# A change to a kernel

A Trainium2 kernel in Tile. Each change is traced through the code before it is run; then its result is given, and at the end why.

## The inputs

From the reference program:

~~~python
D_MODEL = 2048
BATCH = 1
SEQ = 512
DEPTH = 1
CHUNK = 64
N_META = 16
D_RWKV = 1024
RWKV_HEAD = 64
N_RWKV_HEADS = D_RWKV // RWKV_HEAD
D_DECAY_LORA = 64
D_AAA_LORA = 64
D_CONV = 1024
CONV_GROUP = 64
CONV_WIDTH = 3
RMS_EPS = 1e-6
LNX_EPS = 64e-5
RW_COLS = 4 * D_RWKV + D_DECAY_LORA + D_AAA_LORA
CV_COLS = 4 * D_CONV
IN_COLS = RW_COLS + CV_COLS
D_MIX = D_RWKV + D_CONV
kernel_name = "hymba_rwkv7_shortconv_block"
_drawn_inputs = setup_inputs
def setup_inputs(seed: int = 0) -> dict:
    key = jax.random.key(seed)
    ks = jax.random.split(key, 20)
    f32 = jnp.float32
    x = jax.random.normal(ks[0], (BATCH, SEQ, D_MODEL), f32)
    meta_tokens = jax.random.normal(ks[1], (N_META, D_MODEL), f32)
    norm_in_g = 1.0 + 0.05 * jax.random.normal(ks[2], (DEPTH, D_MODEL), f32)
    w_in = jax.random.normal(ks[3], (DEPTH, D_MODEL, IN_COLS), f32) * D_MODEL ** -0.5
    mu_shift = jax.random.uniform(ks[4], (DEPTH, RW_COLS), f32)
    w0 = jax.random.uniform(ks[5], (DEPTH, D_RWKV), f32, minval=-6.0, maxval=1.0)
    w_lora_up = jax.random.normal(ks[6], (DEPTH, D_DECAY_LORA, D_RWKV), f32) * D_DECAY_LORA ** -0.5
    a0 = 0.1 * jax.random.normal(ks[7], (DEPTH, D_RWKV), f32)
    a_lora_up = jax.random.normal(ks[8], (DEPTH, D_AAA_LORA, D_RWKV), f32) * D_AAA_LORA ** -0.5
    k_k = 0.85 + 0.05 * jax.random.normal(ks[9], (DEPTH, D_RWKV), f32)
    k_a = 1.0 + 0.05 * jax.random.normal(ks[10], (DEPTH, D_RWKV), f32)
    r_k = 0.1 * jax.random.normal(ks[11], (DEPTH, N_RWKV_HEADS, RWKV_HEAD), f32)
    lnx_g = 1.0 + 0.05 * jax.random.normal(ks[12], (DEPTH, D_RWKV), f32)
    lnx_b = 0.01 * jax.random.normal(ks[13], (DEPTH, D_RWKV), f32)
    conv_w = jax.random.normal(ks[14], (DEPTH, CONV_WIDTH, D_CONV), f32) * CONV_WIDTH ** -0.5
    w_out = jax.random.normal(ks[15], (DEPTH, D_MIX, D_MODEL), f32) * D_MIX ** -0.5
    norm_f_g = 1.0 + 0.05 * jax.random.normal(ks[16], (D_MODEL,), f32)
    return {"x": x, "meta_tokens": meta_tokens, "norm_in_g": norm_in_g, "w_in": w_in,
            "mu_shift": mu_shift, "w0": w0, "w_lora_up": w_lora_up, "a0": a0,
            "a_lora_up": a_lora_up, "k_k": k_k, "k_a": k_a, "r_k": r_k,
            "lnx_g": lnx_g, "lnx_b": lnx_b, "conv_w": conv_w, "w_out": w_out,
            "norm_f_g": norm_f_g}
def setup_inputs(seed=0):
    import zlib
    import numpy as np
    out = dict(_drawn_inputs(seed))
    spreads = {}
    factors = {'w_lora_up': 3.754,
     'a0': 5.063,
     'k_k': 12.272,
     'k_a': 3.761,
     'lnx_g': 3.981,
     'lnx_b': 28.445}
    for name, (base, spread) in spreads.items():
        noise = np.random.default_rng([zlib.crc32(name.encode()), seed]).standard_normal(out[name].shape)
        drawn = base * np.exp(spread * noise) if base else spread * noise
        out[name] = __import__('jax').numpy.asarray(drawn.astype(out[name].dtype))
    for name, factor in factors.items():
        out[name] = (out[name] * factor).astype(out[name].dtype)
    return out
~~~

## The kernel

This version passes the check below. Parts that the changes do not touch are left out, as marked.

~~~python
from contextlib import ExitStack, nullcontext
import numpy as np
import concourse.bass as bass
import concourse.tile as tile
from concourse import mybir
from concourse._compat import with_exitstack
F32 = mybir.dt.float32
F32R = mybir.dt.float32r
I32 = mybir.dt.int32
AF = mybir.ActivationFunctionType
ALU = mybir.AluOpType
AX = mybir.AxisListType
PSUM = bass.MemoryType.PSUM
DRAM = bass.MemoryType.DRAM
P = 128
DM = 2048
KT = DM // P
SEQ = 512
META = 16
L = SEQ + META
CH = 64
NCH = SEQ // CH + 1
LP = NCH * CH
NPAIR = 8
ALPHA = -0.3032653298563167
RMS_EPS = 1e-6
LNX_EPS = 64e-5
C_ID, C_GM, C_BM, C_ON = 0, 128, 384, 512
C_N = 513
# ... lines 30 to 37 stand in the diff
    tr=3200, lev=3000, cp=4200, out=1500, begin=19500, p=2900, u=2900, s=4200, mid=1000, last=3700, mix=2600,
)
AHEAD, WEIGHTS = 6000, 3000
def _constants():
    c = np.zeros((P, C_N), np.float32)
    c[:, C_ID : C_ID + P] = np.eye(P)
    s = np.arange(CH)[:, None]
    t = np.arange(CH)[None, :]
    strict = (s < t).astype(np.float32)
    incl = (s <= t).astype(np.float32)
    u = np.concatenate([-strict, incl], 1)
    v = np.concatenate([strict, incl], 1)
    gm = np.zeros((P, 2, P), np.float32)
    gm[:CH, 0], gm[CH:, 0] = u, v
    gm[:CH, 1], gm[CH:, 1] = v, u
    c[:, C_GM : C_GM + 256] = gm.reshape(P, 256)
    head = (np.arange(P) // CH)[:, None]
    c[:, C_BM : C_BM + P] = head != (np.arange(P) // CH)[None, :]
    c[:, C_ON] = 1.0
    m = np.zeros((P, CH), np.int32)
    q = s // 16
# ... lines 59 to 62 left out
OUT_SHIFT = 40
def shift_of(what, i, part):
    if what == "out":
        return OUT_SHIFT
    if what in ("B", "gc"):
        return 16
    return 32
@with_exitstack
def hymba_kernel(ctx: ExitStack, tc: tile.TileContext, xt, xtok, front, w_in, w_out, pv, lup, cst, msk, gf, out):
    nc = tc.nc
    ctx.enter_context(tc.manual_schedule(engines={mybir.EngineType.PE}))
    cp = ctx.enter_context(tc.tile_pool(name="cp", bufs=1))
    dp = ctx.enter_context(tc.tile_pool(name="dp", bufs=2, space=DRAM))
    wp = ctx.enter_context(tc.tile_pool(name="wp", bufs=3))
    pvt = cp.tile([P, V_N], F32, name="pvt")
    cs = cp.tile([P, C_N], F32, name="cs")
    ms = cp.tile([P, CH], I32, name="ms")
    mhalf = cp.tile([P, 8], F32, name="mhalf")
    nc.gpsimd.memset(mhalf, -0.5)
    ident = cs[:, C_ID : C_ID + P]
    gmask = cs[:, C_GM : C_GM + 256].rearrange("p (h c) -> p h c", h=2)
# ... lines 84 to 89 stand in the diff
        return pvt[:, off + i : off + i + 1]
    def rsqrt(y, v):
        nc.gpsimd.tensor_tensor(out=y, in0=v, in1=mhalf[:, 0 : v.shape[1]], op=ALU.pow)
    stream = []
    plan = [("lora", 0), ("k", 0), ("r", 0), ("B", 0), ("v", 0), ("k", 1), ("r", 1), ("v", 1), ("g", 0), ("g", 1)]
    for j in range(0, NPAIR, 2):
        if j:
            plan += [(what, i) for i in (j, j + 1) for what in ("k", "r", "v")] + [("g", j), ("g", j + 1)]
        plan += [(what, j // 2) for what in ("C", "h", "B", "gc") if j or what != "B"]
    plan += [(what, i) for i in range(4, NPAIR) for what in ("C", "h", "B", "gc")]
    tile_of = {"r": 0, "k": 8, "v": 16, "g": 24, "lora": 32, "B": 33, "C": 41, "h": 49, "gc": 57}
    for what, i in plan:
        m = tile_of[what] + i
        stream += [w_in[m, :, 0:1024], w_in[m, :, 1024:2048]]
    stream[0:8] = [stream[j] for j in (0, 2, 4, 6, 1, 3, 5, 7)]
    N_IN = len(stream)
    stream += [w_out[0, g] for g in range(3)]
    quarters, chain, low = {}, {}, {}
    state = {"next": 0, "step": 0, "banks": []}
    def parts_of(kind, name):
        t = wp.tile([P, 2 * 512 + 64], F32R, tag="hl", name=name, bufs=6)
# ... lines 111 to 116 left out
    def split_w(q, rq, eng):
        what, i, half = kind_of(q // 2)
        hi, lo = parts_of((what, i, half + q % 2), f"w{q}")
        nc.scalar.copy(hi, rq)
        low[q] = eng.tensor_tensor(out=lo, in0=rq, in1=hi.bitcast(F32), op=ALU.subtract).ins
        quarters[q] = (hi, lo)
    def prefetch(upto):
        while state["next"] < min(upto, len(stream) if chain else N_IN):
# ... lines 125 to 127 left out
            with tc.high_priority(offset=WEIGHTS):
# ... lines 129 to 133 left out
    cq = ph2.enter_context(tc.tile_pool(name="cq", bufs=1, side="right", reuse_waits="tile"))
# ... lines 135 to 140 left out
    rsx = cq.tile([P, 2 * META], F32, name="rsx")
    la = cq.tile([P, 2, L], F32R, name="la")
# ... lines 143 to 146 left out
    smask = cq.tile([P, NCH, CH], F32, name="smask")
    pm = ph1.enter_context(tc.tile_pool(name="pm", bufs=4, space=PSUM))
    pz = ph1.enter_context(tc.tile_pool(name="pz", bufs=2, space=PSUM))
    pi = ph1.enter_context(tc.tile_pool(name="pi", bufs=1, space=PSUM))
    scr_x = [dp.tile([SCR], F32, tag=f"sx{b}", name=f"sx{b}", bufs=1) for b in range(2)]
    tp = ph1.enter_context(tc.tile_pool(name="tp", bufs=1))
    def tr(name, dt=F32):
        return cq.tile([P, LP], dt, tag="tr", name=name, bufs=5)
# ... lines 155 to 160 left out
    pwarm = pi.tile([P, 512], F32, tag="ser", name="pwarm")
    for n in range(8):
        nc.tensor.matmul(pwarm[:, n % 4 * P : n % 4 * P + P], cold, cold, start=True, stop=True)
    accd = cq.tile([P, L], F32, tag="k", name="accd")
    raw = {}
    def view(tag, n):
        dims = {
            "v": [P, LP], "vs": [P, NCH, CH], "ar": [P, NCH, 2, CH], "bk": [P, NCH, 3, CH], "g": [P, SEQ],
            "r0": [P, SEQ], "xT0": [P, NCH, CH], "xT1": [P, NCH, CH], "e1": [P, NCH, CH + 1], "bt": [P, 2, NCH - 1, CH],
        }.get(tag, [P, 2, NCH, P])
        t = cq.tile(dims, F32, tag=tag, name=f"in_{tag}", bufs=2 if tag[0:2] == "xT" else 1)
        return bass.AP(tensor=t.tensor, offset=t.offset, ap=[list(t.ap[0]), [1, n]])
# ... lines 173 to 177 left out
    def split_x(kt, cols=slice(0, L)):
# ... lines 179 to 193 left out
    def split_piece(n, a, t):
        hi, lo = quarters[2 * n]
        cols = slice(a, a + t.shape[1])
        nc.scalar.copy(hi[:, cols], t)
# ... lines 198 to 201 left out
    fr = [view("bt", F0), view("r0", 3 * P), view("bk", F1), view("gt0", F2)]
# ... lines 203 to 216 left out
    load_x("vs", 11, 1)
    nc.sync.dma_start(pvt, pv)
    with tc.manual_schedule(engines={mybir.EngineType.DVE, mybir.EngineType.Activation}):
        split_piece(0, 0, fr[0][:, KT : KT + P])
        split_x(0, slice(0, 272))
        split_x(0, slice(272, L))
# ... lines 223 to 278 left out
    nc.scalar.copy(ones, cs[:, C_BM : C_BM + P])
# ... lines 280 to 284 left out
    def copy_meta():
        for o, x, a, b in ((0, xh, META - 2, META), (2, xl, META - 2, META), (4, xh, 0, META - 2), (META + 2, xl, 0, META - 2)):
            nc.scalar.copy(xh[:, :, L + o : L + o + b - a], x[:, :, a:b].bitcast(F32))
    def copy_scale():
        for o, a, b in ((0, META - 2, META), (2, META - 2, META), (4, 0, META - 2), (META + 2, 0, META - 2)):
            nc.scalar.copy(rsx[:, o : o + b - a], rs[:, a:b])
        nc.scalar.copy(rst, rsx[:, 0:4])
# ... lines 292 to 305 left out
    def steps(ps, ranges, k4, q, ks=range(4), rs_=range(2)):
        hi, lo = quarters[q]
        for r, (a, b) in enumerate(ranges):
            if r not in rs_:
                continue
            for k in ks:
                kt = 4 * k4 + k
                w = slice(k * P, (k + 1) * P)
# ... lines 314 to 338 left out
    def scaled(ranges, ps, dst, base):
        if len(ranges) == 2 and ps[0].shape[1] == SEQ // 2:
            n = ps[1].shape[1] - SEQ // 2
            e = (tp if n == 4 else cq).tile([P, n], F32, tag=f"ex{n}", name="ex", bufs=2)
# ... lines 343 to 355 left out
        for (a, b), p in zip(ranges, ps):
# ... lines 357 to 381 left out
    def use_lora(ps):
# ... lines 383 to 388 left out
        for j, t in enumerate((th, al)):
            nc.scalar.copy(la[0:64, j], t)
# ... lines 391 to 394 left out
    def use(what, i, ps):
        if what == "lora":
            use_lora(ps)
        elif what in ("k", "v"):
            t = cq.tile([P, LP], F32, tag=what, name=f"{what}{i}")
# ... lines 400 to 402 left out
        elif what in ("r", "g"):
            t = cq.tile([P, SEQ], F32, tag=f"r{i % 2}" if what == "r" else "g", name=f"{what}{i}")
            shift_real(ps, tile_of[what] + i, f"{what}{i}", t)
            if what == "g":
                gate(t, f"r{i}")
                later(14000, lambda: nc.sync.dma_start(gated[i], t))
            got[what, i] = t
        elif what == "C":
# ... lines 411 to 413 left out
        elif what == "h":
# ... lines 415 to 430 left out
        elif what == "B":
# ... lines 432 to 436 left out
        else:
# ... lines 438 to 444 left out
            if o is cv:
                later(9000, lambda: nc.sync.dma_start(mixd[8 + i], cv))
# ... lines 447 to 449 left out
    def token_scale_sums():
        pss = pi.tile([P, 8], F32, tag="misc", name="pss")
# ... lines 452 to 460 left out
        yb = cq.tile([P, 5, P], F32, tag="gt0", name="yb")
        nc.gpsimd.tensor_copy(yb, var[:, 1, 0:5].unsqueeze(2).to_broadcast([P, 5, P]))
        return yb
    def token_scale(yb, part):
        prs = pi.tile([P, 512], F32, tag="misc", name="prs")
        if part == 0:
# ... lines 467 to 474 left out
    def mains():
# ... lines 476 to 478 left out
        pd = [pi.tile([P, SEQ], F32, tag="ser", name="ps_B0")]
        four = ((pa, FULL), (pb, FULL), (pc, TAIL), (pd, REAL))
        for k in range(4):
            for n, (ps, rg) in enumerate(four):
                if k == n == 0:
                    hi, lo = quarters[0]
                    for ww, xx, first in ((hi, xh, True), (lo, xh, False), (hi, xl, False)):
                        for p, (a, b) in zip(ps, rg):
# ... lines 487 to 490 left out
        for k4 in range(1, 4):
            for n, (ps, rg) in enumerate(four):
# ... lines 493 to 495 left out
                if (k4, n) == (3, 3):
                    for ks, part in ((range(1), 0), (range(1, 3), 4), (range(3, 4), None)):
                        yield from steps(ps, rg, k4, 2 * h + k4 % 2, ks)
                        if part is not None:
                            token_scale(yb, part)
                        if part == 4:
# ... lines 502 to 522 left out
    def later(ns, fn):
        pending.append((clock[0] + ns, fn))
        pending.sort(key=lambda e: e[0])
# ... lines 526 to 538 left out
    def fill(ns):
        while ns > 0:
            seen = len(ready)
            t = step()
            if t is None:
                return
            ns -= t
            if len(ready) > seen:
                ns += FW["evac"]
# ... lines 548 to 550 left out
    def low_rank(i, j, up, w0, name, pad):
# ... lines 552 to 554 left out
        for a, b in ((0, 272), (272, L)):
# ... lines 556 to 558 left out
            with tc.high_priority(offset=AHEAD):
# ... lines 560 to 564 left out
            fill(FW["lora"])
        return t
    def ahead():
        return tc.high_priority(offset=AHEAD)
    def c3(t):
        return t.rearrange("p (c s) -> p c s", s=CH)
    def lora_up(i):
        raw = cq.tile([P, 2, P], F32, tag="lur", name=f"lur{i}")
        hi = cq.tile([P, 2, P], F32R, tag="luh", name=f"luh{i}")
        lo = cq.tile([P, 2, P], F32R, tag="lul", name=f"lul{i}")
        nc.sync.dma_start(raw, lup[i])
        nc.scalar.copy(hi, raw)
        nc.vector.tensor_tensor(out=lo, in0=raw, in1=hi.bitcast(F32), op=ALU.subtract)
        return hi, lo
    def split(t, name, n):
        hi = tr(f"{name}_h", F32R)[:, 0:n]
        lo = tr(f"{name}_l", F32R)[:, 0:n]
        nc.scalar.copy(hi, t)
        nc.vector.tensor_tensor(out=lo, in0=t, in1=hi.bitcast(F32), op=ALU.subtract)
        return hi, lo
    heads = [(h, slice(64 * h, 64 * h + 64), slice(64 - 64 * h, 128 - 64 * h)) for h in range(2)]
    place = [(i % 2) * 4 + i // 2 for i in range(NPAIR)]
    dd = keep.tile([P, NCH, NPAIR], F32, name="dd")
    def spot(i, row, rows_n, c0, cn, step, o, n):
        d = opd[i]
        return bass.AP(
            tensor=d.tensor, offset=d.offset + (c0 * P + row) * OPW + o, ap=[[OPW, rows_n], [step * P * OPW, cn], [1, n]]
        )
    def stash(i, src, o, n, row=0, rows_n=P, c0=0, cn=NCH, step=1):
# ... lines 594 to 597 left out
    def stash_later(ns, *a):
        later(ns, lambda: stash(*a))
    def second_level(z):
        return [t[:, 256:512].rearrange("p (q k s) -> p q k s", q=2, s=32) for t in z]
    def prepare(i):
# ... lines 603 to 605 left out
        ar = cq.tile([P, NCH, 2, CH], F32, tag="ar", name=f"ar{i}")
        bk = cq.tile([P, NCH, 3, CH], F32, tag="bk", name=f"bk{i}")
        e1 = cq.tile([P, NCH, CH + 1], F32, tag="e1", name=f"e1{i}")
        up = lora_up(i)
        fill(FW["start"] if i else 6700)
# ... lines 611 to 621 left out
        nc.vector.scalar_tensor_tensor(
            out=bk[:, :, 0], in0=c3(k), scalar=hv[:, 2, i : i + 1], in1=c3(te), op0=ALU.mult, op1=ALU.mult
        )
        nc.scalar.copy(bk[64:128, :, 2], bk[64:128, :, 0])
# ... lines 626 to 632 left out
        nc.vector.tensor_tensor(out=bk[:, :, 1], in0=c3(ta), in1=c3(e2), op=ALU.mult)
        nc.gpsimd.tensor_copy(dd[:, :, place[i]], e1[:, :, CH])
# ... lines 635 to 637 left out
        nc.vector.tensor_tensor(
            out=ar[:, 1:NCH, 1], in0=c3(r), in1=e1[:, 1:NCH, 1 : CH + 1], op=ALU.mult
# ... lines 640 to 646 left out
        fill(FW["gram_b" if p else "gram"] + FW["meta"].get(i, 0))
# ... lines 648 to 653 left out
        gt = cq.tile([P, 2, NCH, P], F32, tag=f"gt{p}", name=f"gt{i}")
        nc.gpsimd.memset(gt[:, :, 0, META:P], 0.0)
        def gram(z, c, c0):
            for h, hs, ho in heads:
                nc.tensor.matmul(
                    z[h][:, c - c0],
                    bk[hs, c, h : h + 2, :].rearrange("p a s -> p (a s)"),
                    ar[hs, c].rearrange("p a s -> p (a s)"),
                    start=True, stop=True,
                )
        def gram_meta():
            z = early or next_banks()
            norms = key_norms(z[0][:, 96 : 96 + NS])
            for h, hs, ho in heads:
                nc.tensor.matmul(
                    z[h][:, 0:META],
                    bk[hs, 0, h : h + 2, :].rearrange("p a s -> p (a s)"),
                    ar[hs, 0, 0, 0:META],
# ... lines 672 to 675 left out
            with ahead():
                for h in range(2):
                    nc.vector.tensor_tensor(
                        out=gt[:, h, 0, 0:META], in0=z[h][:, 0:META], in1=gmask[:, h, 0:META], op=ALU.mult
                    )
            with ahead():
                nc.scalar.copy(n2, norms)
# ... lines 683 to 692 left out
        def masked(z, c0, c1):
            with ahead():
                for h in range(2):
                    nc.vector.tensor_tensor(
                        out=gt[:, h, c0:c1],
                        in0=z[h],
                        in1=gmask[:, h].unsqueeze(1).to_broadcast([P, c1 - c0, P]),
                        op=ALU.mult,
                    )
        NS = LP // 4
        n2 = tr(f"n2{i}")[:, 0:NS]
        if late:
            gram_meta()
        za = [pz.tile([P, 4, P], F32, tag="tz", name=f"g{i}_1_{h}") for h in range(2)]
        zc = [pi.tile([P, 4, P], F32, tag=("misc", "ser")[h], name=f"g{i}_5_{h}") for h in range(2)]
        for c in range(1, NCH):
            gram(za if c < 5 else zc, c, (c - 1) // 4 * 4 + 1)
        if not late:
            gram_meta()
        masked(za, 1, 5)
        masked(zc, 5, 9)
        fill(FW["gram2"] - FW["meta"].get(i, 0))
        zb = pi.tile([P, SEQ], F32, tag="ser", name=f"zb{i}")
        nc.tensor.matmul(zb, ones[:, 0:P], rh, start=True, stop=False)
# ... lines 717 to 725 stand in the diff
        def rows(t, h):
            return bass.AP(tensor=t.tensor, offset=t.offset + h * NCH * 4 * BLK, ap=[[CH, CH], [4 * BLK, NCH], [1, CH]])
        def blocks(t):
            return bass.AP(tensor=t.tensor, offset=t.offset, ap=[[BLK, 8 * NCH], [CH, 16], [1, 16]])
        for h in range(2):
            behind(sn[h * LP : (h + 1) * LP].rearrange("(j s) -> j s", s=NS), n2[16 - 16 * h : P : 32])
        for h in range(2):
            behind(rows(sg, h), gt[64 * h : 64 * h + 64, h, :, 0:CH])
        NB = 8 * NCH
# ... lines 735 to 742 stand in the diff
        y = cq.tile([NB, 256], F32, tag="y", name=f"y{i}").rearrange("p (s t) -> p s t", t=16)
        nc.gpsimd.memset(y, 0.0)
        nc.vector.tensor_scalar(out=nd, in0=nd, scalar1=1e-24, scalar2=None, op0=ALU.max)
        nc.vector.reciprocal(nd, nd)
        yf = y.rearrange("p s t -> p (s t)")
        df = d.rearrange("p s t -> p (s t)")
        prod = tr(f"prod{i}")[0:NB, 0:512]
        tt = cq.tile([NB, 64], F32, tag="tt", name=f"tt{i}")
        nc.vector.tensor_copy(yf[:, 0:256:17], nd)
        nc.vector.tensor_tensor(out=tt[:, 0:8], in0=df[:, 1:256:34], in1=nd[:, 0:16:2], op=ALU.mult)
        nc.vector.tensor_tensor(out=yf[:, 1:256:34], in0=tt[:, 0:8], in1=nd[:, 1:16:2], op=ALU.mult)
        def sub(x, r0, c0, dims):
            return bass.AP(tensor=x.tensor, offset=x.offset + r0 * 16 + c0, ap=[list(x.ap[0])] + dims)
        for m in (2, 4, 8):
            for b in range(16 // (2 * m)):
                o = b * 2 * m
                pq = prod[:, : m * m * m].rearrange("p (i j k) -> p i j k", i=m, j=m)
                tq = tt[:, : m * m]
                nc.vector.tensor_tensor(
                    out=pq,
                    in0=sub(d, o, o + m, [[16, m], [0, m], [1, m]]),
# ... lines 764 to 769 left out
                nc.vector.tensor_tensor(
                    out=pq,
                    in0=sub(y, o, o, [[16, m], [0, m], [1, m]]),
                    in1=bass.AP(tensor=tq.tensor, offset=tq.offset, ap=[list(tq.ap[0]), [0, m], [1, m], [m, m]]),
                    op=ALU.mult,
                )
                nc.vector.tensor_reduce(out=sub(y, o, o + m, [[16, m], [1, m]]), in_=pq, op=ALU.add, axis=AX.X)
        xT = cq.tile([P, NCH, CH], F32, tag=f"xT{p}", name=f"xT{i}", bufs=2)
        xo = cq.tile([P, 4, CH], F32, tag=f"xo{p}", name=f"xo{i}", bufs=2)
        def load_inverse():
            for h in range(2):
                nc.sync.dma_start(xT[64 * h : 64 * h + 64], rows(sx, h))
                nc.sync.dma_start(
                    xo[64 - 64 * h : 128 - 64 * h],
                    bass.AP(
                        tensor=sx.tensor, offset=sx.offset + (NCH * 4 * h + 4) * BLK,
                        ap=[[CH, CH], [8 * BLK, 4], [1, CH]],
                    ),
                )
        later((22500 if i == 1 else 20500) if p else 29000, lambda: nc.sync.dma_start(blocks(sx), y))
        later((24500 if i == 1 else 22500) if p else 33000, load_inverse)
# ... lines 791 to 800 stand in the diff
        later(12500, lambda: nc.sync.dma_start(rbd[i], r))
        fill(FW["v"])
        vs = cq.tile([P, NCH, CH], F32, tag="vs", name=f"vs{i}")
# ... lines 804 to 813 stand in the diff
        first = two[0]["i"]
        both = range(2)
        fill(FW["solve"] + FW["more"].get(first, 0))
        run_pending(float("inf"))
        def wide(name):
            return tr(name)[:, 0 : 8 * CH].rearrange("p (q k s) -> p q k s", q=2, s=CH)
        xn = [tr(f"xn{t['i']}") for t in two]
        with ahead():
            for q in both:
                state["turned"] = nc.vector.transpose(
                    xn[q][:, CH:LP], two[q]["xT"][:, 1:NCH].rearrange("p c s -> p (c s)")
                ).ins
        fill(FW["tr"])
        z = [pz.tile([P, 2, 4, CH], F32, tag="tz", name=f"t{first}_{e}") for e in range(2)]
        for q in both:
            for k in range(4):
                for e, c in ((0, 2 * k + 2), (1, 2 * k + 1)):
                    for h, hs, ho in heads:
                        nc.tensor.matmul(
                            z[e][ho if e else hs, q, k], two[q]["gt"][hs, h, c, 0:CH],
                            xn[q][hs, c * CH : (c + 1) * CH], start=True, stop=True,
                        )
        ts_ = [wide(f"ts{first}_{e}") for e in range(2)]
        with ahead():
            for e in range(2):
                nc.scalar.copy(ts_[e], z[e])
        fill(FW["lev"])
        z = [pz.tile([P, 2, 4, CH], F32, tag="tz", name=f"z{first}_{e}") for e in range(2)]
        for q in both:
            xT, xo = two[q]["xT"], two[q]["xo"]
            for k in range(4):
                for h, hs, ho in heads:
                    nc.tensor.matmul(z[0][hs, q, k], ts_[0][hs, q, k], xT[hs, 2 * k + 2], start=True, stop=True)
                for h, hs, ho in heads:
                    nc.tensor.matmul(z[1][hs, q, k], ts_[1][ho, q, k], xo[ho, k], start=True, stop=True)
        quads = [(h, slice(64 * h, 64 * h + 32), slice(64 * h + 32, 64 * h + 64)) for h in range(2)]
        other = [slice(96, 128), slice(32, 64)]
        xm = [cq.tile([P, NCH - 1, 32], F32, tag=f"xm{q}", name=f"xm{two[q]['i']}") for q in both]
        with ahead():
            for q in both:
                xT, xo = two[q]["xT"], two[q]["xo"]
                for e in range(2):
                    nc.vector.copy_predicated(
                        xT[:, 2 - e : NCH : 2], ms.unsqueeze(1).to_broadcast([P, 4, CH]), z[e][:, q]
                    )
                nc.vector.transpose(xm[q], xT[:, 1:NCH, 0:32])
            for q in both:
                xT, xo = two[q]["xT"], two[q]["xo"]
                for h, lo, hi in quads:
                    nc.vector.tensor_copy(xo[other[h], :, 32:CH], xT[hi, 1 : NCH - 1 : 2, 32:CH])
        fill(FW["cp"])
        fill(FW["tr"])
        def level_a(z):
            for q in both:
                for k in range(4):
                    for e, c in ((0, 2 * k + 2), (1, 2 * k + 1)):
                        for h, lo, hi in quads:
                            nc.tensor.matmul(
                                z[e][other[h] if e else hi, q, k], two[q]["gt"][lo, h, c, 32:CH],
# ... lines 873 to 875 left out
        def take_a(z):
            tm_[:] = [cq.tile([P, 2, 4, 32], F32, tag=f"tm{e}", name=f"tm{first}_{e}") for e in both]
            with ahead():
                for e in both:
                    for h, lo, hi in quads:
                        nc.scalar.copy(tm_[e][hi], z[e][hi])
# ... lines 882 to 894 left out
        def take_b(z):
            with ahead():
                for q in both:
                    for e in both:
                        for h, lo, hi in quads:
                            nc.vector.tensor_copy(two[q]["xT"][lo, 2 - e : NCH : 2, 32:CH], z[e][lo, q])
            later(5500, put_inverse)
        def put_inverse():
            for t in two:
                if t["i"] % 2 == 0:
                    stash(t["i"], t["xT"], O_X, CH)
                else:
                    for h, hs, ho in heads:
                        stash(t["i"], t["xT"][hs], O_X, CH, 64 - 64 * h, 64)
        tm_ = []
        if first < NPAIR - 2:
            state["levels"] = [level_a, level_b]
            fill(2 * FW["lev"] - 3000 + FW["out"])
            return
        for level in (level_a, level_b):
            level([pz.tile([P, 2, 4, 32], F32, tag="tz", name=f"{level.__name__}{first}_{e}") for e in both])()
            fill(FW["lev"] if level is level_a else FW["begin"])
    def load_chunk(ch, c, pairs, ops):
        n = OPW if c < NCH - 1 else O_B
        for i in pairs:
# ... lines 920 to 932 stand in the diff
                    for e in range(2):
# ... lines 934 to 942 stand in the diff
            with ahead():
                for e in range(2):
                    nc.scalar.activation(pn[:, e], z[e][:, 0], AF.Copy, scale=-1.0)
            if c and not last:
                load_chunk(ch, c + 1, range(4, NPAIR), ops)
            fill(FW["p"])
            for k in range(4):
                for e in range(2):
                    t = ops[c, 2 * k + e]
# ... lines 952 to 1000 stand in the diff
                with ahead():
                    if c:
                        nc.vector.tensor_tensor(out=new, in0=zs, in1=st, op=ALU.add)
# ... lines 1004 to 1018 stand in the diff
            )
        yq = yt.rearrange("p (j s) -> p j s", s=CH)
        nc.scalar.activation(yq, yc, AF.Square)
        nc.vector.tensor_reduce(out=nv[:, 1], in_=yq, op=ALU.add, axis=AX.X)
        nc.gpsimd.tensor_scalar(
            out=nv[:, 2], in0=nv[:, 1], scalar1=1.0 / CH, scalar2=LNX_EPS, op0=ALU.mult, op1=ALU.add
        )
        rsqrt(nv[:, 3], nv[:, 2])
        nc.vector.tensor_tensor(out=yc, in0=yc, in1=spread(3), op=ALU.mult)
        nc.vector.transpose(yt, yc.rearrange("p j s -> p (j s)"))
        def put():
            for b in range(4):
                nc.sync.dma_start(
                    bass.AP(
                        tensor=yd.tensor,
                        offset=yd.offset + (b // 2) * NPAIR * CH * SEQ + (c - 1) * CH + 32 * (b % 2),
                        ap=[[SEQ, 32], [32 * SEQ, 2 * NPAIR], [1, 32]],
                    ),
                    yt[32 * b : 32 * b + 32].rearrange("p (t s) -> p t s", s=32),
                )
        later(10500, put)
    for i in range(0, NPAIR, 2):
        invert([prepare(i), prepare(i + 1)])
    until("g", NPAIR - 1)
    run_pending(float("inf"))
    ph2.close()
    with tc.tile_pool(name="ch", bufs=1, side="right", reuse_waits="tile") as ch:
        recur(ch)
    pp = ctx.enter_context(tc.tile_pool(name="pp", bufs=1, side="right", reuse_waits="tile"))
    mix = [pp.tile([P, 4, SEQ], F32, tag=f"R{m}", name=f"mix{m}") for m in range(4)]
    for j in range(NPAIR + 4, KT):
        if ("gc", j - NPAIR) not in ready:
            direct[j] = mix[j // 4][:, j % 4]
    pt = ExitStack()
    gp = pt.enter_context(tc.tile_pool(name="gp", bufs=1, side="right", reuse_waits="tile"))
    parts = {}
    HT = SEQ // 2
    T0, T1 = slice(0, HT), slice(HT, SEQ)
    def split_mix(j):
        n = HT if j < NPAIR else SEQ
        parts[j] = [pp.tile([P, n], F32R, name=f"m{a}{j}") for a in range(2)]
        mh, ml = parts[j]
        raw = mix[j // 4][:, j % 4]
        if j < NPAIR:
            rb = gp.tile([P, SEQ], F32, tag="rb", name=f"rb{j}", bufs=3)
            gg = gp.tile([P, SEQ], F32, tag="gg", name=f"gg{j}", bufs=3)
# ... lines 1065 to 1071 stand in the diff
                    out=raw, in0=x, scalar=hl[:, w, j : j + 1], in1=z, op0=o, op1=(ALU.add, ALU.mult)[w]
                )
        elif j not in direct:
            nc.sync.dma_start(raw, mixd[j])
        nc.scalar.copy(mh, raw[:, 0:n])
        nc.vector.tensor_tensor(out=ml, in0=raw[:, 0:n], in1=mh.bitcast(F32), op=ALU.subtract)
    forms = {"S3": (0, T1), "S5": (0, T0), "S1": (2, T1), "S4": (2, T0)}
    def quarter(k, tk, q):
        return mix[2 * k + q][:, :, tk]
    def sums(q):
        a11, a21, a12, a22 = quarter(0, T0, q), quarter(0, T1, q), quarter(1, T0, q), quarter(1, T1, q)
        nc.vector.tensor_tensor(out=a22, in0=a22, in1=a21, op=ALU.subtract)
        nc.vector.tensor_tensor(out=a21, in0=a11, in1=a21, op=ALU.subtract)
        nc.vector.scalar_tensor_tensor(out=a11, in0=a22, scalar=-1.0, in1=a11, op0=ALU.mult, op1=ALU.subtract)
        nc.vector.scalar_tensor_tensor(out=a12, in0=a11, scalar=-1.0, in1=a12, op0=ALU.mult, op1=ALU.subtract)
    for j in range(NPAIR, NPAIR + 4):
        split_mix(j)
        fill(FW["last"])
    run_pending(float("inf"))
    for j in range(NPAIR):
        split_mix(j)
        fill(FW["mix"])
# ... lines 1094 to 1099 left out
    for j in range(NPAIR + 4, KT):
        while ("gc", j - NPAIR) not in ready:
# ... lines 1102 to 1117 left out
    def split_form(f, q):
# ... lines 1119 to 1121 left out
        nc.scalar.copy(hi, x)
# ... lines 1123 to 1132 left out
    def left(prod, jj, part, s):
        w = LEFT[prod]
        tk = slice(s * P, (s + 1) * P)
        if isinstance(w, str):
            return sform[w, jj // 4][part][:, jj % 4, tk]
        if w == 0:
            return parts[jj][part][:, tk]
        return parts[NPAIR + jj][part][:, w][:, tk]
# ... lines 1141 to 1158 left out
    def split_unit(unit, t, home=None):
        for q in range(2):
# ... lines 1161 to 1165 left out
            nc.scalar.copy(hi, rq)
            last = nc.vector.tensor_tensor(out=lo, in0=rq, in1=hi.bitcast(F32), op=ALU.subtract)
            right[unit, q] = (hi, lo)
        if unit[:2] == (1, "M3"):
            last_low[unit[2]] = last.ins
        if unit[:2] == (0, "M7"):
            last_low[unit[1:]] = last.ins
    def here(t, n):
        return xa[t][:, n * 512 : (n + 1) * 512] if n < 2 else xb[n - 2][:, t]
    def onto(t, n, ps, op):
        h = here(t, n)
        nc.vector.tensor_tensor(out=h, in0=h, in1=ps, op=op)
    def squares(t, n, part=None):
        o = slice(0, 512) if part is None else slice(256 * part, 256 * part + 256)
        sq = pw.tile([P, 512], F32, tag="sqj", name=f"sqj{n}_{t}_{part}")
        j = (0, 1, 3, 2)[n] + (part or 0)
        nc.scalar.activation(sq[:, o], here(t, n)[:, o], AF.Square, scale=DM**-0.5, accum_out=ssq[:, t, j : j + 1])
    def gain(t, n, eng, o=slice(0, 512)):
        h = here(t, n)[:, o]
# ... lines 1185 to 1196 left out
    def close(half, prod, z):
# ... lines 1198 to 1200 left out
        for s in range(2):
            d, p, t = shared[s], z[s], 2 + s
            if prod == "M1":
                nc.scalar.copy(d, p)
                onto(s, n, p, ALU.add)
            elif prod == "P5":
                onto(t, n + 1, p, ALU.subtract)
                onto(s, n + 1, p, ALU.subtract)
            elif prod == "M7":
                onto(t, n + 1, p, ALU.subtract)
                onto(t, n, p, ALU.add)
            elif prod == "M3":
                onto(s, n + 1, p, ALU.subtract)
            elif prod == "Q6":
# ... lines 1215 to 1219 left out
            elif prod == "P4":
# ... lines 1221 to 1238 left out
    def gain(t, n, eng, o=slice(0, 512)):
        h = here(t, n)[:, o]
# ... lines 1241 to 1243 left out
        tiles = [
            pw.tile([P, 4, HT], F32R, tag=f"{f}0{a}", name=f"home{g}{a}").rearrange("p a b -> p (a b)") for a in range(2)
        ]
# ... lines 1247 to 1331 left out
    def finish(t, ns):
        r = scales[t]
        o = out[t * P : (t + 1) * P]
        for n in ns:
            if n:
                x, a, b = here(t, n), 512 * n, 512 * n + 512
# ... lines 1338 to 1342 left out
    def finish_last(t):
        r = scales[t]
        o = out[t * P : (t + 1) * P]
        nc.vector.tensor_scalar(out=here(t, 2), in0=here(t, 2), scalar1=r, scalar2=1.0, op0=ALU.mult, op1=ALU.mult)
        nc.sync.dma_start(o[:, 1024:1536], here(t, 2))
        nc.scalar.activation(here(t, 0), here(t, 0), AF.Copy, scale=r)
        nc.scalar.dma_start(o[:, 0:512], here(t, 0))
        nc.gpsimd.tensor_scalar(out=here(t, 3), in0=here(t, 3), scalar1=r, scalar2=1.0, op0=ALU.mult, op1=ALU.mult)
        nc.vector.tensor_scalar(out=here(t, 1), in0=here(t, 1), scalar1=r, scalar2=1.0, op0=ALU.mult, op1=ALU.mult)
        nc.sync.dma_start(o[:, 512:1024], here(t, 1))
        nc.scalar.dma_start(o[:, 1536:DM], here(t, 3))
    with tc.manual_schedule(engines={mybir.EngineType.DVE, mybir.EngineType.Activation, mybir.EngineType.Pool}):
# ... lines 1355 to 1364 left out
        nc.vector.tensor_tensor(out=here(0, 2), in0=here(0, 2), in1=end, op=ALU.add)
# ... lines 1366 to 1369 left out
        ends = [po.tile([P, 256], F32, tag="o", name=f"end{part}") for part in range(2)]
        for part in range(2):
            cols = slice(256 * part, 256 * part + 256)
            for jj in range(8):
                hi, lo = right[(1, "M2", jj // 2), jj % 2]
                for n, (m, w) in enumerate(((0, hi), (1, hi), (0, lo))):
                    nc.tensor.matmul(
                        ends[part], left("M2", jj, m, 1), w[:, cols], start=(jj == 0 and n == 0), stop=(jj == 7 and n == 2)
                    )
            h = here(1, 2)[:, cols]
            nc.vector.tensor_tensor(out=h, in0=h, in1=ends[part], op=ALU.add)
            squares(1, 2, part)
            gain(1, 2, nc.vector, cols)
            if part == 0:
# ... lines 1384 to 1387 left out
def _layout(i):
# ... lines 1389 to 1393 left out
    w, xv, xo = np.array(w), slice(16, 32), slice(0, NPAIR)
# ... lines 1395 to 1400 left out
    def swapped(a, first, last):
        a = np.array(cols(a))
        a[:, first:last] = np.roll(a[:, first:last], CH, 0)
        return a
    cw = np.asarray(i["conv_w"])[0]
    pv = np.concatenate(
        [cols(i["norm_in_g"]), swapped(i["mu_shift"], 16, 32)]
        + [cols(i[n]) for n in ("w0", "a0", "k_k", "k_a")]
        + [swapped(i[n], 0, NPAIR) for n in ("lnx_g", "lnx_b")]
# ... lines 1410 to 1439 left out
~~~

## The check

Each version is built for the chip and then run in the instruction-level simulator with its race detector on. The run must end, and the outputs must be finite and agree with the reference within bounds. A version can fail by a data race, a semaphore race, a deadlock, NaN or inf, wrong values, a read of memory that it has not written, or a refusal by the build. The simulator fills memory that was never written with NaN and refuses most reads of bytes that still belong to an earlier tile. Tile gives a tile its slot at its first write; tiles of one tag take their slots in the order in which the code first writes them, while other ready work may be reordered; a deadlock over slots is found when the kernel is built. The race detector takes semaphore waits and drains, with what follows from them, as order. Queue order serves between TensorE's matmuls and transposes, except in the row-tile case below; on another engine it does not order a compute instruction's write after an earlier compute instruction's read, whatever the distance. It also counts as data races, when nothing orders them, two engines on one PSUM bank and 32-partition quadrant, reads included; two matmuls from different row tiles of one tiling mode into one bank and quadrant; and two Pool instructions in which different Q7 cores both read or both write the same 16 partitions, the cores being counted from each operand's start partition. A wait on an engine's compute instruction covers its earlier compute instructions. Most reads of SBUF or PSUM bytes last written under another tensor's name are refused, padding included.

## Change 1, to the kernel above

~~~diff
--- before.py
+++ after.py
@@ -30,8 +30,8 @@
 V_NG, V_MU, V_W0, V_A0, V_KK, V_KA, V_LG, V_LB, V_RK, V_CW = 0, 16, 49, 57, 65, 73, 81, 89, 97, 105
 V_N = 129
 BLK = CH * 16 + 16
-OPW = 9 * CH
-O_AR, O_KK, O_BR, O_X, O_V, O_B, O_K = 0, 128, 256, 320, 384, 448, 512
+OPW = 8 * CH
+O_AR, O_KK, O_YW, O_X, O_B = 0, 128, 192, 320, 384
 SCR = NCH * 8 * BLK + 64
 FW = dict(
     evac=34, start=1062, lora=2200, gram=8800, meta={0: 2000}, gram_b=13500, gram2=5500, misc=2000, v=2000, vt=1000, solve=24500, more={0: 5500, 2: 2400},
@@ -84,6 +84,7 @@
     opd = [dp.tile([NCH * P * OPW], F32, tag=f"opd{j}", name=f"opd{j}", bufs=1) for j in range(NPAIR)]
     rbd = [dp.tile([P, SEQ], F32, tag=f"rbd{j}", name=f"rbd{j}", bufs=1) for j in range(NPAIR)]
     gated = [dp.tile([P, SEQ], F32, tag=f"gated{j}", name=f"gated{j}", bufs=1) for j in range(NPAIR)]
+    vd = dp.tile([NCH * 2 * CH * NPAIR * CH], F32, tag="vd", name="vd", bufs=1)
     yd = dp.tile([2 * NPAIR * CH, SEQ], F32, tag="yd", name="yd", bufs=1)
     mixd = {j: dp.tile([P, SEQ], F32, tag=f"mixd{j}", name=f"mixd{j}", bufs=1) for j in range(NPAIR, KT)}
     def col(off, i=0):
@@ -717,9 +718,9 @@
         nc.tensor.matmul(zb, ones[:, 0:P], rl, start=False, stop=True)
         nc.scalar.copy(r, zb)
         fill(FW["misc"])
-        bt = cq.tile([P, NCH - 1, 2, CH // 2, 2], F32, tag="bt", name=f"bt{i}")
+        bt = cq.tile([P, 2, NCH - 1, CH], F32, tag="bt", name=f"bt{i}")
         for a in range(2):
-            nc.vector.transpose(bt[:, :, :, :, a], bk[:, 0 : NCH - 1, a].rearrange("p c (t s) -> p c t s", t=2))
+            nc.vector.transpose(bt[:, a], bk[:, 0 : NCH - 1, a])
         sg = dp.tile([SCR], F32, tag="sg", name=f"sg{i}")
         sn = dp.tile([2 * LP], F32, tag="sn", name=f"sn{i}")
         sx = scr_x[i % 2]
@@ -735,8 +736,9 @@
         d = cq.tile([NB, 256], F32, tag="d", name=f"d{i}").rearrange("p (s t) -> p s t", t=16)
         stash_later(1500, i, ar.rearrange("p c a s -> p c (a s)"), O_AR, 2 * CH)
         for h, hs, ho in heads:
-            stash_later(5500 + 1000 * h, i, gt[ho, h], O_KK, 2 * CH, 64 * h, 64)
-            stash_later(7500 + 1000 * h, i, gt[hs, h, :, CH:P], O_BR, CH, 64 * h, 64)
+            stash_later(5500 + 1000 * h, i, gt[ho, h, :, 0:CH], O_KK, CH, 64 - 64 * h, 64)
+            stash_later(6000 + 1000 * h, i, gt[ho, h, :, CH:P], O_YW + 64 * h, CH, 64 - 64 * h, 64)
+            stash_later(7500 + 1000 * h, i, gt[hs, h, :, CH:P], O_YW + 64 * h, CH, 64 * h, 64)
         nd = cq.tile([NB, 16], F32, tag="nd", name=f"nd{i}")
         behind(d, blocks(sg))
         behind(nd, sn.rearrange("(p s) -> p s", s=16))
@@ -791,10 +793,12 @@
         for h, hs, ho in heads:
             for b in range(2):
                 for t in range(2):
-                    stash_later(
-                        9000 + 900 * (4 * h + 2 * b + t), i, bt[64 * h + 32 * b : 64 * h + 32 * b + 32, :, t].rearrange("p c s a -> p c (s a)"),
-                        O_B + 64 * b, 64, 64 * h + 32 * t, 32, 0, NCH - 1,
-                    )
+                    for a in range(2):
+                        stash_later(
+                            9000 + 900 * (4 * h + 2 * b + t) + 450 * a, i,
+                            bt[64 * h + 32 * b : 64 * h + 32 * b + 32, a, :, 32 * t : 32 * t + 32],
+                            O_B + 64 * h + 32 * b, 32, 64 * (1 - h if a else h) + 32 * t, 32, 0, NCH - 1,
+                        )
         until("v", i)
         v = got["v", i]
         nc.vector.tensor_tensor(out=r, in0=r, in1=v[:, CH:LP], op=ALU.mult)
@@ -804,10 +808,14 @@
         nc.vector.transpose(vs.rearrange("p c s -> p (c s)"), v)
         for b in range(4):
             for t in range(2):
-                stash_later(
-                    14000 + 1000 * (2 * b + t), i, vs[32 * b : 32 * b + 32, :, 32 * t : 32 * t + 32], O_V + 32 * (b % 2), 32,
-                    64 * (1 - b // 2) + 32 * t, 32,
-                )
+                later(14000 + 1000 * (2 * b + t), lambda b=b, t=t: nc.sync.dma_start(
+                    bass.AP(
+                        tensor=vd.tensor,
+                        offset=vd.offset + (64 * (1 - b // 2) + 32 * t) * NPAIR * CH + place[i] * CH + 32 * (b % 2),
+                        ap=[[NPAIR * CH, 32], [2 * CH * NPAIR * CH, NCH], [1, 32]],
+                    ),
+                    vs[32 * b : 32 * b + 32, :, 32 * t : 32 * t + 32],
+                ))
         fill(FW["vt"])
         return dict(gt=gt, xT=xT, xo=xo, i=i)
     def invert(two):
@@ -920,13 +928,24 @@
             t = ch.tile([P, OPW], F32, tag=f"ct{i}", name=f"ct{i}_{c}", bufs=2)
             nc.sync.dma_start(t[:, 0:n], spot(i, 0, P, c, 1, 1, 0, n))
             ops[c, i] = t
+    def load_values(ch, c, ops):
+        uv = ch.tile([P, 2, NPAIR, CH], F32, tag="uv", name=f"uv{c}", bufs=2)
+        for h, hs, ho in heads:
+            n = CH * NPAIR * CH
+            nc.sync.dma_start(
+                uv[ho, h],
+                vd[(2 * c + h) * n : (2 * c + h + 1) * n].rearrange("(s j d) -> s j d", j=NPAIR, d=CH),
+            )
+        ops[c] = uv
     def recur(ch):
         ops = {}
-        load_chunk(ch, 0, range(NPAIR), ops)
-        load_chunk(ch, 1, range(NPAIR), ops)
+        for c in range(2):
+            load_values(ch, c, ops)
+            load_chunk(ch, c, range(NPAIR), ops)
         st = None
         for c in range(NCH):
             last = c == NCH - 1
+            uv = ops[c]
             z = [pz.tile([P, 2, 4, CH], F32, tag="tz", name=f"rz{c}_{e}") for e in range(2)]
             for k in range(4):
                 for part in range(0 if c else 1, 2):
@@ -934,9 +953,10 @@
                         t = ops[c, 2 * k + e]
                         o = O_KK if part else O_AR
                         for h, hs, ho in heads:
+                            m = ho if part else hs
                             nc.tensor.matmul(
-                                z[e][ho if e else hs, 0, k], t[hs, o : o + CH],
-                                t[hs, O_V : O_V + CH] if part else st[hs, 4 * e + k],
+                                z[e][ho if e else hs, 0, k], t[m, o : o + CH],
+                                uv[m, h, 4 * e + k] if part else st[m, 4 * e + k],
                                 start=(part == 0 or c == 0), stop=(part == 1),
                             )
             pn = ch.tile([P, 2, 4, CH], F32, tag="pn", name=f"pn{c}", bufs=2)
@@ -952,49 +972,37 @@
                     for h, hs, ho in heads:
                         m = ho if e else hs
                         nc.tensor.matmul(z[e][hs, 1, k], t[m, O_X : O_X + CH], pn[m, e, k], start=True, stop=True)
-            u = ch.tile([P, 2, 4, CH], F32, tag="u", name=f"u{c}", bufs=2)
             with ahead():
-                nc.scalar.copy(u[:, 0], z[0][:, 1])
-                nc.vector.tensor_copy(u[:, 1], z[1][:, 1])
+                for h, hs, ho in heads:
+                    nc.scalar.copy(uv[hs, h, 0:4], z[0][hs, 1])
+                    nc.vector.tensor_copy(uv[hs, h, 4:8], z[1][hs, 1])
             fill(FW["u"])
-            here, there = [], []
             if not last:
                 zs = pi.tile([P, NPAIR, CH], F32, tag="misc", name=f"zs{c}")
             if c:
-                zy = pi.tile([P, NPAIR - 1, CH], F32, tag="ser", name=f"zy{c}")
+                zy = (pi.tile([P, 4, CH], F32, tag="ser", name=f"zy{c}"), z[0][:, 0])
             for k in range(4):
+                for e in range(2 if c else 0):
+                    t, j = ops[c, 2 * k + e], 4 * e + k
+                    for h, hs, ho in heads:
+                        nc.tensor.matmul(
+                            zy[e][hs if e else ho, k], t[hs, O_AR + CH : O_AR + 2 * CH], st[hs, j], start=True, stop=False
+                        )
                 for e in range(2):
                     t, j = ops[c, 2 * k + e], 4 * e + k
-                    if not last:
-                        bb = t[:, O_B : O_B + 2 * CH].rearrange("p (s a) -> p a s", a=2)
-                        here += [(zs, j, bb[:, 0], 0, u[:, e, k], 0, 2), (zs, j, bb[:, 1], 0, t[:, O_V : O_V + CH], 1, 2)]
-                    if c and j < NPAIR - 1:
-                        there += [
-                            (zy, j, st[:, j], O_AR + CH, t, 0, 3),
-                            (zy, j, t[:, O_V : O_V + CH], O_KK + CH, t, 1, 3),
-                            (zy, j, u[:, e, k], O_BR, t, 2, 3),
-                        ]
-                    elif c:
-                        here += [
-                            (z[0][:, 0], 0, t, O_AR + CH, st[:, j], 0, 3),
-                            (z[0][:, 0], 0, t, O_KK + CH, t[:, O_V : O_V + CH], 1, 3),
-                            (z[0][:, 0], 0, t, O_BR, u[:, e, k], 2, 3),
-                        ]
-            steps_ = max(len(here), len(there))
-            for n in range(steps_):
-                if c == NCH - 2 and n == steps_ // 2:
-                    fill(FW["mid"])
-                if n < len(here):
-                    d, j, t, o, x, a, b = here[n]
                     for h, hs, ho in heads:
-                        w = t[hs, o : o + CH] if o else t[hs]
-                        nc.tensor.matmul(d[hs, j], w, x[hs], start=(a == 0), stop=(a == b - 1))
-                if n < len(there):
-                    d, j, x, o, t, a, b = there[n]
-                    for h, hs, ho in heads:
-                        nc.tensor.matmul(d[ho, j], t[hs, o : o + CH], x[hs], start=(a == 0), stop=(a == b - 1))
+                        o = O_B + 64 * h
+                        if not last:
+                            nc.tensor.matmul(zs[hs, j], t[:, o : o + CH], uv[:, h, j], start=True, stop=True)
+                    for h, hs, ho in heads[:: -1 if e == 0 else 1]:
+                        o = O_YW + 64 * h
+                        if c:
+                            nc.tensor.matmul(
+                                zy[e][hs if e else ho, k], t[:, o : o + CH], uv[:, h, j], start=False, stop=True
+                            )
             if c + 2 < NCH:
                 load_chunk(ch, c + 2, range(0, 4), ops)
+                load_values(ch, c + 2, ops)
             if not last:
                 new = ch.tile([P, NPAIR, CH], F32, tag="st", name=f"st{c}", bufs=2)
                 scale = dd[:, c].unsqueeze(2).to_broadcast([P, NPAIR, CH])
@@ -1004,15 +1012,15 @@
                     nc.vector.tensor_tensor(out=new, in0=new if c else zs, in1=scale, op=ALU.mult)
                 st = new
             if c:
-                norm(ch, (zy, z[0][:, 0, 0:1]), c)
-            fill(FW["s"] if c == NCH - 2 else FW["s"] + FW["mid"])
+                norm(ch, zy, c)
+            fill(FW["s"] + FW["mid"])
     def norm(ch, zs, c):
         nv = ch.tile([P, 4, NPAIR], F32, tag="nv", name=f"nv{c}", bufs=2)
         yc = ch.tile([P, NPAIR, CH], F32, tag="yc", name=f"yc{c}", bufs=2)
         yt = ch.tile([P, NPAIR * CH], F32, tag="yt", name=f"yt{c}", bufs=2)
         def spread(j):
             return nv[:, j].unsqueeze(2).to_broadcast([P, NPAIR, CH])
-        for z, j in zip(zs, (slice(0, NPAIR - 1), slice(NPAIR - 1, NPAIR))):
+        for z, j in zip(zs, (slice(0, 4), slice(4, NPAIR))):
             nc.vector.tensor_reduce(out=nv[:, 0, j], in_=z, op=ALU.add, axis=AX.X)
             nc.vector.scalar_tensor_tensor(
                 out=yc[:, j], in0=spread(0)[:, j], scalar=-1.0 / CH, in1=z, op0=ALU.mult, op1=ALU.add
@@ -1065,7 +1073,7 @@
             nc.sync.dma_start(rb, rbd[j])
             nc.sync.dma_start(gg, gated[j])
             for h, hs, ho in heads:
-                o = ((1 - h if place[j] == NPAIR - 1 else h) * NPAIR + place[j]) * CH
+                o = ((1 - h if place[j] >= 4 else h) * NPAIR + place[j]) * CH
                 nc.sync.dma_start(raw[hs], yd[o : o + CH])
             for x, w, z, o in ((raw, 0, rb, ALU.mult), (raw, 1, gg, ALU.add)):
                 nc.vector.scalar_tensor_tensor(
~~~

### Trace

1. The hunks, in order.
- `OPW` 576 to 512; `O_KK`=128 (64 wide), `O_YW`=192 (2×64), `O_X`=320, `O_B`=384 (2×64). Touches `opd`, `ct{i}`.
- New DRAM tile `vd`, 9×2×64×8×64 = 589824 elements.
- `bt` becomes [P,2,8,64]; transposes write `bt[:, a]`.
- `gt` stashes: three per head, with new rows and offsets.
- `bt` stashes: 16 DMAs of 32 columns.
- `vs` goes to `vd`.
- New `load_values`, tag `uv` [P,2,8,64], bufs=2, in `ch`.
- First level of `recur`: part 1 reads partitions `ho`.
- `u` removed; copies into `uv`; `zy` = (tag "ser" bank, `z[0][:, 0]`); new 128-row matmuls.
- `norm` splits 4 and 4; the `yd` read swaps for `place >= 4`.

2. Is every byte of a loaded row written? Columns 0:128 come from the `ar` stash. 128:192: h=0 writes rows 64-127, h=1 rows 0-63. 192+64h: rows `ho` from the 6000 stash, rows `hs` from the 7500 stash. 320:384: `put_inverse`. `O_B`: for h=0, a=0 gives rows 0+32t and a=1 rows 64+32t, columns 384+32b; for h=1, a=0 gives rows 64+32t and a=1 rows 0+32t, columns 448+32b. Chunks 0..7 are covered, and chunk 8 loads only `n = O_B` = 384 columns. All loaded bytes have a writer, and no two stashes overlap.

3. Does `vd` match its reader? Write offset for b=0,t=0: row 64, chunk stride 128×512 = 65536, columns `place[i]*64`. For b=3,t=1: row 32, column +32. Four b and two t cover 128 rows × 64 columns per pair; eight `place` values cover 512 columns. The reader takes block `2*c+h` of n = 32768 elements, that is rows 64h..64h+63, the same rows that formerly held `O_V` for head h. Last read ends at 18×32768 = 589824, the tile's size. The delayed DMAs are issued by `run_pending(float("inf"))` before `recur`.

4. Who writes `uv`? `uv[ho, h]` by DMA, `uv[hs, h, 0:4]` by ScalarE from `z[0]`, `uv[hs, h, 4:8]` by VectorE from `z[1]`. Part 1 reads only `uv[ho, h]`, already loaded. The full reads `uv[:, h, j]` follow the copies in code. The two engines read different `tz` tiles, so different banks. Pairing: `O_B+64h` rows `hs` hold a=h·… by step 2: a=0 on rows 64h = `hs`, against u; a=1 on `ho`, against v. That reproduces the old two-term sum. `O_YW+64h` likewise pairs `O_BR` data with u and `O_KK+CH` data with v.

5. Slots of `uv`. uv0 and uv1 take both slots; `load_values(ch, c + 2, ops)` stands after the last matmul that reads uv c. c=6 loads uv8; c=7 and 8 load none. No cycle forms. Space: `uv` adds 2×4096 bytes, `u` frees 2×2048, sixteen `ct` buffers free 256 each; net zero.

6. First level, banks against row tiles. Each `z[e]` is 2×4×64×4 = 2048 bytes, one bank. The row tile is the operands' start partition, `m`. Before the change, `z[0][hs]` was always written from row tile `hs` and `z[1][ho]` always from `hs`: one row tile per output half. After it, trip c=1, k=0:
- part 0, e=0, h=0: `z[0][0:64,0,0]`, operands `t[0:64]`, `st[0:64]`, row tile 0.
- part 0, e=0, h=1: `z[0][64:128]`, row tile 64.
- part 0, e=1: `z[1][64:128]` from row 0, `z[1][0:64]` from row 64.
- part 1, e=0, h=0: `z[0][0:64,0,0]`, `m = ho`, operands `t[64:128]`, `uv[64:128]`, row tile 64.
- part 1, e=1, h=0: `z[1][64:128]` from row 64.
All are 64×64 tiles, one tiling mode. So bank `z[0]`, quadrants 0-1, receives a write from row tile 0 and, four matmuls later, an accumulate from row tile 64. The Trainium skill, "PSUM — Partial Sum Buffer", states that different row tiles cannot use one bank at once, that software must synchronise them, and that this was measured to raise a collision.

7. Does a wait separate them? Both are TensorE instructions in one accumulation group, `start=(part == 0 or c == 0), stop=(part == 1)`. Nothing on another engine lies between. The part 1 matmul may carry a wait for the `uv` or `t` DMA, but those semaphores count DMAs issued earlier and do not follow from the part 0 matmul. Tile gives these two TensorE instructions on one bank queue order only, and the check does not accept queue order across row tiles of one tiling mode in one bank and quadrant. The pair is unordered for every k and every c from 1 to 8.

8. Is c=0 earlier at fault? Only part 1 runs: `z[0][hs]` always from row `ho`, one row tile per half. The second level writes `z[0][hs, 1, k]` from row `hs`, a different row tile, but it reads `pn`, whose ScalarE copy read `z[e][:, 0]` after all first-level matmuls; that wait chain orders it. `zs` gets only 128-row matmuls. Chunk 0 is clean, so c=1 is the first hit.

9. The `zy` groups. For e=1, `z[0][hs, 0, k]` is written from row `hs`, matching the second level's row in that bank; the `uv` wait also covers it. For e=0, `zy[0][ho, k]` comes from row `hs` throughout. The closing matmul uses 128 rows, another tiling mode, outside the printed rule. Written-bits: per k the group opens and closes before k+1's `start=True`; `zs` sits in the "misc" bank. Sums accumulate properly, and `z[0][:, 1]` keeps its data since only bits are cleared.

10. Output halves. e=0 (places 0-3) writes `ho` as before; e=1 (places 4-7) writes `hs`, as place 7 did. `place[j] >= 4` extends the swap to exactly those. The `bt` shape equals the dims in `view`, and the transpose has 8×64 elements per partition on both sides. The body of `stash` is left out and is not judged.

11. Weighing. Coverage, indices, slots and accumulation flags hold. The one fault found is in the first level of `recur`: from c=1, k=0, part 0 from row tile `hs` and part 1 from row tile `ho` write the same bank and quadrants in one tiling mode with queue order alone. It is present on every schedule, and the build has no printed reason to refuse it. The forecast is a data race, reported as a PSUM conflict on a `tz` tile `rz1_e`.

Verdict before the run: it fails with a data race (chance of passing: 7 in 100).

### Result

The version failed with a data race.

~~~text
PsumBankConflict: PSUM bank conflict (core 0): PE WRITE(rz1_0_8633) and the earlier PE WRITE(rz1_0_8633) both use PSUM bank 4, partitions 0-31, and nothing orders them: the earlier instruction is PE instruction #5354 and engine PE is only synchronized with PE instructions through #5312. PSUM collision: two Tensor Engine matmuls from different row tiles (stationary operands at SBUF partitions 0 and 64, tiling mode 64x64) write the same PSUM bank quadrant (partitions 0-63 and 0-63) without ordering. The PE array runs different row tiles of one tiling mode concurrently; on trn2 this is NRT error 1004 (PSUM_COLLISION) at 4 or more fp32 columns per matmul and silently wrong sums at 1-2 columns.
Prior Instruction I-8635 :  PE Matmult wait:S[DVE_49]>=976 out=[dt.float32@rz1_0_8633_set:[[512, 64], [1, 64]]] in=[dt.float32@st0_8570_set:[[512, 64], [1, 64]], dt.float32@ct0_1_8423_set:[[512, 64], [1, 64]]] start_tensor_calc=True stop_tensor_calc=False tile_size=(64, 64) tile_position=(0, 0) 
Current Instruction I-8639 :  PE Matmult wait:S[DMAHW3_49]>=1024 out=[dt.float32@rz1_0_8633_set:[[512, 64], [1, 64]]] in=[dt.float32@uv1_8420_set+65536:[[1024, 64], [1, 64]], dt.float32@ct0_1_8423_set+32896:[[512, 64], [1, 64]]] start_tensor_calc=False stop_tensor_calc=True tile_size=(64, 64) tile_position=(64, 0) 
~~~

## Trying a fix

Step 6 found it: I-8635 is part 0 of `z[0][0:64]` at row tile 0, I-8639 its part 1 at row tile 64 (`uv1` +65536, `ct0_1` +32896, both row 64). Part 1 must read `hs`, so v and u exchange halves in `uv`, with their coefficients.

~~~diff
--- before.py
+++ after.py
@@ -737,7 +737,7 @@
         stash_later(1500, i, ar.rearrange("p c a s -> p c (a s)"), O_AR, 2 * CH)
         for h, hs, ho in heads:
-            stash_later(5500 + 1000 * h, i, gt[ho, h, :, 0:CH], O_KK, CH, 64 - 64 * h, 64)
-            stash_later(6000 + 1000 * h, i, gt[ho, h, :, CH:P], O_YW + 64 * h, CH, 64 - 64 * h, 64)
-            stash_later(7500 + 1000 * h, i, gt[hs, h, :, CH:P], O_YW + 64 * h, CH, 64 * h, 64)
+            stash_later(5500 + 1000 * h, i, gt[ho, h, :, 0:CH], O_KK, CH, 64 * h, 64)
+            stash_later(6000 + 1000 * h, i, gt[ho, h, :, CH:P], O_YW + 64 * h, CH, 64 * h, 64)
+            stash_later(7500 + 1000 * h, i, gt[hs, h, :, CH:P], O_YW + 64 * h, CH, 64 - 64 * h, 64)
         nd = cq.tile([NB, 16], F32, tag="nd", name=f"nd{i}")
         behind(d, blocks(sg))
@@ -798,5 +798,5 @@
                             9000 + 900 * (4 * h + 2 * b + t) + 450 * a, i,
                             bt[64 * h + 32 * b : 64 * h + 32 * b + 32, a, :, 32 * t : 32 * t + 32],
-                            O_B + 64 * h + 32 * b, 32, 64 * (1 - h if a else h) + 32 * t, 32, 0, NCH - 1,
+                            O_B + 64 * h + 32 * b, 32, 64 * (h if a else 1 - h) + 32 * t, 32, 0, NCH - 1,
                         )
         until("v", i)
@@ -934,5 +934,5 @@
             n = CH * NPAIR * CH
             nc.sync.dma_start(
-                uv[ho, h],
+                uv[hs, h],
                 vd[(2 * c + h) * n : (2 * c + h + 1) * n].rearrange("(s j d) -> s j d", j=NPAIR, d=CH),
             )
@@ -954,8 +954,7 @@
                         o = O_KK if part else O_AR
                         for h, hs, ho in heads:
-                            m = ho if part else hs
                             nc.tensor.matmul(
-                                z[e][ho if e else hs, 0, k], t[m, o : o + CH],
-                                uv[m, h, 4 * e + k] if part else st[m, 4 * e + k],
+                                z[e][ho if e else hs, 0, k], t[hs, o : o + CH],
+                                uv[hs, h, 4 * e + k] if part else st[hs, 4 * e + k],
                                 start=(part == 0 or c == 0), stop=(part == 1),
                             )
@@ -972,9 +971,9 @@
                     for h, hs, ho in heads:
                         m = ho if e else hs
-                        nc.tensor.matmul(z[e][hs, 1, k], t[m, O_X : O_X + CH], pn[m, e, k], start=True, stop=True)
+                        nc.tensor.matmul(z[e][ho, 1, k], t[m, O_X : O_X + CH], pn[m, e, k], start=True, stop=True)
             with ahead():
                 for h, hs, ho in heads:
-                    nc.scalar.copy(uv[hs, h, 0:4], z[0][hs, 1])
-                    nc.vector.tensor_copy(uv[hs, h, 4:8], z[1][hs, 1])
+                    nc.scalar.copy(uv[ho, h, 0:4], z[0][ho, 1])
+                    nc.vector.tensor_copy(uv[ho, h, 4:8], z[1][ho, 1])
             fill(FW["u"])
             if not last:
~~~

Both first-level parts now read rows `hs`, one row tile per output half. The second level changes row tile in both banks, but waits for the `pn` copies; `zy[1]` then changes it back behind the `uv` copies of the same bank. Contractions keep their pairs, and DMA count and space are unchanged. The remaining risks are that last wait, 64-row openings closed by 128-row matmuls, and the left-out body of `stash`; a pass is likelier than not. Chance of passing: 77 in 100.

The patched version passed the check.

The pass confirms that v on `hs` and u on `ho` keep their pairs, and that the `pn` and `uv` copies order the new row-tile changes; it was not run on a chip. The patch cures the fault and gives up nothing of the change. The cause's "Part 1 must read `hs`" is too strong: moving `st` and the `O_AR` rows to `ho` would also give one row tile. No hunk was tested alone.

## Why change 1 failed

The rule stands in the message and in the Trainium skill, "PSUM — Partial Sum Buffer": different row tiles may not use one bank at once, and software must synchronise them. In the kernel before the change both parts read `t[hs, ...]`, so each output half had one row tile and queue order served. A chip is harmed whenever the two matmuls overlap: the page reports error 1004 at 4 or more fp32 columns, and these write 64.

The trace in hindsight. Steps 6 and 7 decided it and hold; step 8 placed the first hit at c=1, as the run showed. Step 2 rested on the left-out body of `stash`, which step 10 says is not judged. Step 8's order at c=0 rested on a wait chain that Tile generates; the patched version relies on the same chain in every trip. Step 9 cleared the 128-row `zy` matmuls; they stand in the patched version and passed, as do `zs`, `vd` and `uv`, with the halves of v and u exchanged. Its remark that `zy[1]` matches the second level's row no longer applies there: the wait for the `uv` copies orders the pair.

To carry over. When a change moves a matmul's SBUF operands to another start partition, or its output to another bank or quadrant, list for each PSUM bank and quadrant the row tile of every matmul that writes it. Two row tiles of one tiling mode there need an order that waits or a drain give, directly or through another engine, even inside one accumulation group.
